# A change to a kernel

A Trainium2 kernel in Tile for eight cores. Each change is traced through the code before it is run; then its result is given, and at the end why.

## The inputs

From the reference program:

~~~python
D_MODEL = 2048
BATCH = 1
SEQ = 512
DEPTH = 2
GRID_W = 64
CTX_LEN = 256
HEAD_DIM = 128
Q_BLOCK = 128
ROPE_BASE = 10000.0
EPS = 1e-6
NEG_INF = -1e30
A_HEADS = 8
A_QK_DIM = 64
A_V_DIM = 128
B_HEADS = 8
B_KV_HEADS = 2
WINDOW = 128
NBAND = (WINDOW + Q_BLOCK - 1) // Q_BLOCK
PAD = NBAND * Q_BLOCK
BAND = (2 * NBAND + 1) * Q_BLOCK
C_HEADS = 8
C_KV_HEADS = 2
D_HEADS = 8
D_Q_RANK = 512
D_KV_RANK = 256
D_NOPE = 128
D_ROPE = 64
D_V = 128
A_Q = A_HEADS * 2 * A_QK_DIM
A_K = A_HEADS * 2 * A_QK_DIM
A_V = A_HEADS * A_V_DIM
A_IN = A_Q + A_K + A_V
B_Q = B_HEADS * HEAD_DIM
B_K = B_KV_HEADS * HEAD_DIM
B_V = B_KV_HEADS * HEAD_DIM
B_IN = B_Q + B_K + B_V
C_Q = C_HEADS * HEAD_DIM
C_K = C_KV_HEADS * HEAD_DIM
C_V = C_KV_HEADS * HEAD_DIM
C_IN = C_Q + C_K + C_V
D_IN = D_Q_RANK + D_KV_RANK + D_ROPE
MIX_WIDTH = A_HEADS * A_V_DIM + B_HEADS * HEAD_DIM
EVEN_IN = A_IN + B_IN + MIX_WIDTH
ODD_IN = C_IN + D_IN + MIX_WIDTH
N_EVEN = (DEPTH + 1) // 2
N_ODD = DEPTH // 2
def setup_float32(seed: int = 0) -> dict:
    key = jax.random.key(0)
    ks = jax.random.split(key, 23)
    n = lambda k, shape, s: jax.random.normal(k, shape, jnp.float32) * s
    gain = lambda k, shape: 1.0 + 0.02 * jax.random.normal(k, shape, jnp.float32)
    return {
        "x": n(ks[0], (BATCH, SEQ, D_MODEL), 1.0),
        "c": n(ks[1], (BATCH, D_MODEL), 1.0),
        "ctx": n(ks[2], (BATCH, CTX_LEN, D_MODEL), 1.0),
        "c_ctx": n(ks[3], (D_MODEL,), 1.0),
        "w_mod": n(ks[4], (DEPTH, D_MODEL, 3 * D_MODEL), 0.5 * D_MODEL ** -0.5),
        "b_mod": n(ks[5], (DEPTH, 3 * D_MODEL), 0.01),
        "norm_g": gain(ks[6], (DEPTH, D_MODEL)),
        "w_o": n(ks[7], (DEPTH, MIX_WIDTH, D_MODEL), MIX_WIDTH ** -0.5),
        "final_g": gain(ks[8], (D_MODEL,)),
        "e_w_in": n(ks[9], (N_EVEN, D_MODEL, EVEN_IN), D_MODEL ** -0.5),
        "a_lam_q1": n(ks[10], (N_EVEN, A_QK_DIM), 0.1),
        "a_lam_k1": n(ks[11], (N_EVEN, A_QK_DIM), 0.1),
        "a_lam_q2": n(ks[12], (N_EVEN, A_QK_DIM), 0.1),
        "a_lam_k2": n(ks[13], (N_EVEN, A_QK_DIM), 0.1),
        "a_sub_g": gain(ks[14], (N_EVEN, A_V_DIM)),
        "b_sink": n(ks[15], (N_EVEN, B_HEADS), 1.0),
        "o_w_in": n(ks[16], (N_ODD, D_MODEL, ODD_IN), D_MODEL ** -0.5),
        "c_q_g": gain(ks[17], (N_ODD, HEAD_DIM)),
        "c_k_g": gain(ks[18], (N_ODD, HEAD_DIM)),
        "d_q_a_g": gain(ks[19], (N_ODD, D_Q_RANK)),
        "d_kv_a_g": gain(ks[20], (N_ODD, D_KV_RANK)),
        "d_w_q_b": n(ks[21], (N_ODD, D_Q_RANK, D_HEADS * (D_NOPE + D_ROPE)), D_Q_RANK ** -0.5),
        "d_w_kv_b": n(ks[22], (N_ODD, D_KV_RANK, D_HEADS * (D_NOPE + D_V)), D_KV_RANK ** -0.5),
    }
def setup_float32(seed=0):
    import zlib
    import numpy as np
    out = dict(_drawn_inputs(seed))
    spreads = {}
    factors = {'b_mod': 8.0,
     'norm_g': 8.0,
     'final_g': 23.87,
     'a_lam_q1': 8.0,
     'a_lam_k1': 3.508,
     'a_lam_q2': 200.0,
     'a_lam_k2': 3.92,
     'a_sub_g': 8.0,
     'b_sink': 8.0,
     'c_q_g': 8.0,
     'c_k_g': 8.0,
     'd_q_a_g': 8.0,
     'd_kv_a_g': 8.0,
     'd_w_q_b': 5.155}
    for name, (base, spread) in spreads.items():
        noise = np.random.default_rng([zlib.crc32(name.encode()), seed]).standard_normal(out[name].shape)
        drawn = base * np.exp(spread * noise) if base else spread * noise
        out[name] = __import__('jax').numpy.asarray(drawn.astype(out[name].dtype))
    for name, factor in factors.items():
        out[name] = (out[name] * factor).astype(out[name].dtype)
    return out
def setup_inputs():
    return {k: jnp.asarray(v).astype(jnp.bfloat16) for k, v in setup_float32(0).items()}
~~~

## The kernel

This version passes the check below. Parts that the changes do not touch are left out, as marked.

~~~python
import math
import ml_dtypes
import numpy as np
import concourse.tile as tile
from concourse import bass, mybir
F32 = mybir.dt.float32
BF = mybir.dt.bfloat16
HF = mybir.dt.float16
ACT = mybir.ActivationFunctionType
ALU = mybir.AluOpType
AX = mybir.AxisListType
EPS = 1e-6
GROUPS = [list(range(8))]
MASKED = -1e30
def input_shard_spec():
    cores = ("core_a", "core_b", "hbm")
    return {
        "x": (None, None, cores),
        "ctx": (None, None, cores),
        "w_o": (None, None, cores),
        "norm_g": (None, cores),
        "final_g": (cores,),
    }
def _bc(a, d, n):
    shape = list(a.shape)
    shape[d] = n
    return a.broadcast_to(shape)
def _angles(dim):
    rows = 512 // 64
    row = np.repeat(np.arange(rows), 64).astype(np.float32)
    col = np.tile(np.arange(64), rows).astype(np.float32)
    n = dim // 4
    inv = (np.float32(10000.0) ** (-np.arange(n, dtype=np.float32) / np.float32(n))).astype(np.float32)
    ang = np.concatenate([row[:, None] * inv[None], col[:, None] * inv[None]], axis=-1)
    return np.cos(ang).astype(np.float32), np.sin(ang).astype(np.float32)
def _tables():
# ... lines 37 to 48 left out
    perm = np.zeros((128, 2, 128), np.float32)
    for i, h in enumerate((32, 64)):
        for m in range(128):
            if (m // h) % 2 == 0:
                perm[m + h, i, m] = -1.0
            else:
                perm[m - h, i, m] = 1.0
    return tT, perm, own.reshape(8 * 96, 192)
def kernel(tc, ins, outs):
# ... lines 58 to 77 left out
    with ExitStack() as es:
# ... lines 79 to 90 left out
        def order(*engines):
            manual.clear()
            manual.update(engines)
            region[0].__exit__(None, None, None)
            region[0] = tc.manual_schedule(engines={getattr(mybir.EngineType, e) for e in engines})
            region[0].__enter__()
        def scores():
            return psc.tile([128, 1024], F32, name="sc")
        def pj():
            return ppj.tile([128, 1024], F32, name="pj")
        def tps(dt=HF):
            return ptp.tile([128, 1024], dt, name="tps")
        def ops():
            return po.tile([128, 512], F32, name="ops")
        loads = []
        wait_load = mybir.DependencyInfo(mybir.DependencyClass.Sync, mybir.DependencyReason.DATA)
        def kslices(dst, src):
            return nc.sync.dma_start(out=dst, in_=src.rearrange("(k p) n -> p k n", p=128))
        def paced(dst, src):
            nk, n = dst.shape[1], dst.shape[2]
            step = nk if nk * n <= 1024 else max(2, 2048 // n)
            for k in range(0, nk, step):
                e = min(nk, k + step)
                i = kslices(dst[:, k:e, :], src[128 * k:128 * e, :])
                if len(loads) > 1:
                    tc.add_manual_dep(i.ins, loads[-2].ins.name, wait_load, reason="pace")
                loads.append(i)
        class Filler:
            def __init__(self):
                self.gens = []
                self.post = []
                self.clock = 0.0
                self.done = 0
            def add(self, *gens):
                self.gens.extend(gens)
            def later(self, us, fn):
                self.post.append([self.clock + us, fn])
            def spend(self, us):
                self.clock += us
                for p in list(self.post):
                    if p[0] <= self.clock:
                        self.post.remove(p)
                        p[1]()
            def step(self):
                try:
                    self.spend(next(self.gens[0]))
                except StopIteration:
                    self.gens.pop(0)
                    self.done += 1
            def run(self, us):
                end = self.clock + us
                while self.clock < end and self.gens:
                    self.step()
                self.spend(max(0.0, end - self.clock))
            def until(self, n):
                while self.done < n:
                    self.step()
            def drain(self):
                while self.gens:
                    self.step()
                while self.post:
                    self.spend(0.5)
        cvec = cp.tile([128, 2, 16], BF, name="cvec")
        nc.scalar.dma_start(out=cvec[:, 0, :], in_=ins["c"][0].rearrange("(p k) -> p k", k=16))
        nc.scalar.dma_start(out=cvec[:, 1, :], in_=ins["c_ctx"][:].rearrange("(p k) -> p k", k=16))
        identb = cp.tile([128, 128], BF, name="identb")
        nc.scalar.dma_start(out=identb[:], in_=ident_d[:])
        vrow = ap.tile([100, 128], BF, name="kvs")
        nc.scalar.dma_start(out=vrow[0:96, :], in_=ins["b_mod"][:].rearrange("l (t p) -> (l t) p", p=128))
        nc.scalar.dma_start(out=vrow[96:100, :], in_=ins["norm_g"][:].rearrange("l (t p) -> (l t) p", p=128))
        def load_wm(name, parts):
            t = wp.tile([128, 16, len(parts), 256], BF, name=name)
            for i, (l, sec) in enumerate(parts):
                nc.sync.dma_start(
                    out=t[:, :, i, :],
                    in_=ins["w_mod"][l][:, bass.ds(psp * 256 + 2048 * sec, 256)].rearrange("(p k) n -> p k n", k=16))
            return t
        xnat = ap.tile([128, 6, 256], BF, name="xnat")
# ... lines 169 to 172 left out
        W0a = wp.tile([128, 16, 4, 128], BF, name="t4")
        def load_a(s):
            kslices(W0a[:, :, s, :], w0[:, bass.ds(psp * 128 + 1024 * s, 128)])
        load_a(2)
        load_a(0)
        ident = cp.tile([128, 128], HF, name="ident")
        nc.vector.tensor_copy(ident[:], identb[:])
        identf = cp.tile([128, 128], F32, name="identf")
        nc.vector.tensor_copy(identf[:], identb[:])
        onesb = cp.tile([128, 1], HF, name="onesb")
        nc.vector.memset(onesb[:], 1.0)
        onesf = cp.tile([128, 128], F32, name="onesf")
        nc.vector.memset(onesf[:], 1.0)
        mhalf = cp.tile([128, 8], F32, name="mhalf")
        nc.vector.memset(mhalf[:], -0.5)
        def rsqrt(dst, src):
            n = src.shape[1]
            nc.gpsimd.tensor_tensor(out=dst, in0=src, in1=mhalf[0:src.shape[0], 0:n], op=ALU.pow)
        def block(outs_, n, stream=None):
            return tc.collective(replica_groups=GROUPS, shared_outs=outs_, sems=n, stream=stream)
        def bcast(cc, i, dst, src, pat="R p f -> S p R f"):
            inc = cc.remote_dma_broadcast_einops(dst, src, remote_sem=cc.sems[i], repeat=pat)
            cc.wait_inc(cc.sems[i], inc, acquire=[dst])
        def allgather(dst, src, stream=None):
            with block([dst], 1, stream) as cc:
                bcast(cc, 0, dst, src)
        cth = cp.tile([128, 2, 16], F32, name="cth")
# ... lines 200 to 202 left out
        cs = cp.tile([128, 16, 2, 2], HF, name="cs")
# ... lines 204 to 206 left out
        vT = cp.tile([128, 100], F32, name="vT")
        bm = cp.tile([128, 6, 2], F32, name="bm")
        def load_vT():
            t_ = tps(BF)
            nc.tensor.transpose(t_[:, 0:100], vrow[:], identb[0:100, 0:100])
            nc.vector.tensor_copy(vT[:], t_[:, 0:100])
            nc.vector.tensor_copy(bm[:], vT[:, 0:96].rearrange("p (a j) -> p a j", j=16)[:, :, bass.ds(pdve * 2, 2)])
        modT = cp.tile([128, 12, 2], F32, name="modT")
        def mod_mm(ps, c0, wm, i, t):
            for k in range(16):
                nc.tensor.matmul(ps[:, c0:c0 + 4], lhsT=wm[:, k, i, 128 * t:128 * t + 128],
                                 rhs=cs[:, k].rearrange("p h v -> p (h v)"), start=(k == 0), stop=(k == 15))
        def mod_fin(ps, c0, j):
            m = sp.tile([128, 4], F32, name="mod_s")
            nc.vector.tensor_copy(m[:], ps[:, c0:c0 + 4])
            nc.vector.scalar_tensor_tensor(out=modT[:, j, :], in0=m[:, 0:2], scalar=bm[:, (j // 6) * 3 + j % 3, (j // 3) % 2:(j // 3) % 2 + 1], in1=m[:, 2:4],
                                           op0=ALU.add, op1=ALU.add)
        acol = cp.tile([128, 2, 2, 2], F32, name="acol")
        def mod_cols(l, t):
            nc.vector.tensor_scalar(acol[:, l, t, :], modT[:, l * 6 + t * 3 + 1, :], 1.0,
                                    vT[:, 96 + 2 * l + t:97 + 2 * l + t], op0=ALU.add, op1=ALU.mult)
        xT = ap.tile([128, 2, 768], F32, name="xT")
        sq = ap.tile([128, 2, 768], HF, name="sq")
# ... lines 230 to 235 left out
        def stats_send(cc, i, got, n):
            ps = scores()
            for d0 in range(0, n, 512):
                d1 = min(n, d0 + 512)
                for t in range(2):
                    nc.tensor.matmul(ps[0:1, d0:d1], lhsT=onesb[:], rhs=sq[:, t, d0:d1], start=(t == 0), stop=(t == 1))
            row = tp.tile([1, 768], F32, name="gth", bufs=1)
            nc.scalar.copy(row[:, 0:n], ps[0:1, 0:n])
            bcast(cc, i, got[:, 0:n], row[:, 0:n], "R v f -> S (R v) f")
        def stats_got():
            return tp.tile([8, 768], F32, name="rowg", bufs=1)
        def stats_rstd(got, n):
            ps = ops()
            for j in range(n // 128):
                nc.tensor.matmul(ps[:, j:j + 1], lhsT=got[:, 128 * j:128 * j + 128], rhs=onesf[0:8, 0:1],
                                 start=True, stop=True)
            m = sp.tile([128, 8], F32, name="rs_m")
            nc.vector.tensor_scalar(m[:, 0:n // 128], ps[:, 0:n // 128], 256.0 / 2048, EPS, op0=ALU.mult, op1=ALU.add)
            r = sp.tile([128, 8], F32, name="rs_r")
            rsqrt(r[:, 0:n // 128], m[:, 0:n // 128])
            return r
        rb = ap.tile([128, 768], F32, name="rb")
        oc = cp.tile([98, 96], F32, name="oc")
        lh2 = cp.tile([98, 96], F32, name="lh2")
        def rstd_bcast(got):
            r = stats_rstd(got, 768)
            dg = tp.tile([128, 6, 128], F32, name="u")
# ... lines 263 to 268 left out
            rbo = tp.tile([98, 96], F32, name="rbo", bufs=1)
# ... lines 270 to 273 left out
        def new_hs(name):
            return ap.tile([128, 2, 770], HF, name=name)
        def put_h(hs, l, t):
            nc.vector.tensor_scalar(hs[:, t, 0:512], xT[:, t, 0:512], acol[:, l, t, 0:1], None, op0=ALU.mult)
            nc.scalar.activation(hs[:, t, 512:768], xT[:, t, 512:768], ACT.Copy, scale=acol[:, l, t, 1:2])
            nc.gpsimd.tensor_copy(hs[:, t, 768:770], modT[:, l * 6 + t * 3, :])
        def put_lo(lo, hs, l, t):
            for v, (a, b) in enumerate([(0, 512), (512, 768)]):
                nc.vector.scalar_tensor_tensor(out=lo[:, t, a:b], in0=xT[:, t, a:b], scalar=acol[:, l, t, v:v + 1],
                                               in1=hs[:, t, a:b], op0=ALU.mult, op1=ALU.subtract)
            nc.gpsimd.tensor_tensor(out=lo[:, t, 768:770], in0=modT[:, l * 6 + t * 3, :], in1=hs[:, t, 768:770],
                                    op=ALU.subtract)
# ... lines 286 to 289 left out
        hgs = [ap.tile([128, 8, 770], HF, name="big%d" % t) for t in range(2)]
        hlo = wp.tile([128, 2, 8, 770], HF, name="lo")
# ... lines 292 to 308 left out
        HI = [hgs[0][:], hgs[1][:]]
        LO = [hlo[:, 0], hlo[:, 1]]
        perm = cp.tile([128, 2, 128], F32, name="perm")
        nc.sync.dma_start(out=perm[:], in_=perm_d[:].rearrange("p (t n) -> p t n", t=2))
        townt = cp.tile([96, 192], F32, name="townt")
        nc.sync.dma_start(out=townt[:], in_=own_d[bass.ds(psp * 96, 96), :])
        nc.sync.dma_start(out=oc[:], in_=oc_d[:])
        lamv = cp.tile([128, 4, 64], BF, name="lamv")
        for i, nm in enumerate(["a_lam_q1", "a_lam_k1", "a_lam_q2", "a_lam_k2"]):
            nc.sync.dma_start(out=lamv[:, i, :], in_=_bc(ins[nm][0:1, :], 0, 128))
        sinkb = cp.tile([128, 1], BF, name="sinkb")
        nc.sync.dma_start(out=sinkb[:], in_=_bc(ins["b_sink"][0:1, bass.ds(psp, 1)], 0, 128))
        subg = cp.tile([128, 1], BF, name="subg")
        nc.sync.dma_start(out=subg[:], in_=ins["a_sub_g"][0].rearrange("(p o) -> p o", o=1))
        mask = cp.tile([128, 256], BF, name="mask")
        nc.sync.dma_start(out=mask[:], in_=mask_d[:])
        gqb = cp.tile([128, 1], BF, name="gqb")
        nc.sync.dma_start(out=gqb[:], in_=ins["c_q_g"][0].rearrange("(p o) -> p o", o=1))
        gk = cp.tile([96, 128], BF, name="gk")
        nc.sync.dma_start(out=gk[:], in_=_bc(ins["c_k_g"][0:1, :], 0, 96))
        gqa = cp.tile([96, 512], BF, name="gqa")
        nc.sync.dma_start(out=gqa[:], in_=_bc(ins["d_q_a_g"][0:1, :], 0, 96))
        gkva = cp.tile([96, 256], BF, name="gkva")
        nc.sync.dma_start(out=gkva[:], in_=_bc(ins["d_kv_a_g"][0:1, :], 0, 96))
        fg = cp.tile([128, 256], BF, name="fg")
        nc.sync.dma_start(out=fg[:], in_=_bc(ins["final_g"][:].rearrange("(o n) -> o n", o=1), 0, 128))
        tabT = cp.tile([128, 4, 512], F32, name="tabT")
# ... lines 336 to 340 left out
        W0g = wp.tile([128, 16, 2, 128], BF, name="t6")
# ... lines 342 to 345 left out
        W0v = wp.tile([128, 16, 256], BF, name="wo0")
        kslices(W0v[:], w0[:, 4352:4608])
        W0k = wp.tile([128, 16, 256], BF, name="t1")
# ... lines 349 to 351 left out
        def rope(dst, src, cos, sin, g, h):
            p = src.shape[0]
            ta = tp.tile([128, 256], F32, name="ropea", bufs=1)
            tb = tp.tile([128, 256], F32, name="ropeb", bufs=1)
# ... lines 356 to 364 left out
        def rope_mm(src, kind, p=128, ps=None):
            ps = ops() if ps is None else ps
            nc.tensor.matmul(ps[0:p, :], lhsT=perm[0:p, kind, 0:p], rhs=src, start=True, stop=True)
            return ps
        def ropeT(dst, src, ps, kind, p=128, scale=1.0):
            qc = tp.tile([128, 512], F32, name="rqc", bufs=1)
            qs = tp.tile([128, 512], F32, name="rqs", bufs=1)
            nc.vector.scalar_tensor_tensor(out=qc[0:p, :], in0=src, scalar=scale, in1=tabT[0:p, 2 * kind, :],
                                           op0=ALU.mult, op1=ALU.mult)
            nc.vector.scalar_tensor_tensor(out=qs[0:p, :], in0=ps[0:p, :], scalar=scale, in1=tabT[0:p, 2 * kind + 1, :],
                                           op0=ALU.mult, op1=ALU.mult)
            nc.gpsimd.tensor_tensor(out=dst, in0=qc[0:p, :], in1=qs[0:p, :], op=ALU.add)
        def project(s, parts, W, n):
            last = len(parts) - 1
            for i, h in enumerate(parts):
                for R in range(8):
                    a, z, k = (i == 0 and R == 0), (i == last and R == 7), 2 * R + i % 2
                    nc.tensor.matmul(s[:, 0:512], lhsT=W(k), rhs=h[:, R, 0:512], start=a, stop=z)
                    if n > 512:
                        nc.tensor.matmul(s[:, 512:n + 2], lhsT=W(k), rhs=h[:, R, 512:n + 2], start=a, stop=z)
                    else:
                        nc.tensor.matmul(s[:, 512:514], lhsT=W(k), rhs=h[:, R, 768:770], start=a, stop=z)
                    yield 0.4 if n > 512 else 0.28
        def denorm(s, n):
            bcols = sp.tile([128, 2], F32, name="bc")
            nc.vector.tensor_copy(bcols[:], s[:, n:n + 2])
            u = tp.tile([128, 768], F32, name="u")
            nc.vector.tensor_tensor(out=u[:, 0:n], in0=s[:, 0:n], in1=rb[:, 0:n], op=ALU.mult)
            nc.scalar.activation(u[:, 0:512], u[:, 0:512], ACT.Identity, bias=bcols[:, 0:1])
            if n > 512:
                nc.vector.tensor_scalar(u[:, 512:n], u[:, 512:n], bcols[:, 1:2], None, op0=ALU.add)
            return u
        fill = Filler()
        qkT = ap.tile([128, 3, 2, 768], HF, name="qkT")
        vA = ap.tile([128, 6, 128], HF, name="vA")
        gT = ap.tile([128, 2, 768], HF, name="gT")
        SB = 128 ** -0.5
        def gen_v():
            s = scores()
            yield from project(s, HI, lambda k: W0a[:, k, 2, :], 768)
            u = denorm(s, 768)
            raw = tp.tile([128, 768], HF, name="raw", bufs=1)
            nc.scalar.copy(raw[:], u[:])
            def post():
                t_ = tps()
                for j in range(6):
                    nc.tensor.transpose(t_[:, 128 * j:128 * j + 128], raw[:, 128 * j:128 * j + 128], ident[:])
                nc.scalar.copy(vA[:], t_[:, 0:768].rearrange("p (j n) -> p j n", n=128))
            fill.later(3.2, post)
        def gen_qk(pool, w, slot, kind, scale):
            s = pool()
            yield from project(s, HI + LO, lambda k: W0a[:, k, w, :], 768)
            u = denorm(s, 768)
            def post():
                ropeT(u[:, 0:512], u[:, 0:512], rope_mm(u[:, 0:512], kind), kind, scale=scale)
                nc.gpsimd.tensor_scalar(u[:, 512:768], u[:, 512:768], scale, None, op0=ALU.mult)
                nc.scalar.copy(qkT[:, slot, 0, :], u[:])
                nc.vector.tensor_tensor(out=qkT[:, slot, 1, :], in0=u[:], in1=qkT[:, slot, 0, :], op=ALU.subtract)
            fill.later(2.6, post)
        def gen_gate(W, h, hg, n):
            s = pj()
            yield from project(s, hg, lambda k: W[:, k, h, :], n)
            u = denorm(s, n)
            th = tp.tile([128, 768], HF, name="gth", bufs=1)
            nc.scalar.activation(th[:, 0:n], u[:, 0:n], ACT.Tanh, scale=0.5)
            nc.vector.scalar_tensor_tensor(out=gT[:, h, 0:n], in0=th[:, 0:n], scalar=1.0, in1=u[:, 0:n],
                                           op0=ALU.add, op1=ALU.mult)
        after = mybir.DependencyInfo(mybir.DependencyClass.NoSync, mybir.DependencyReason.DATA)
        def hold(i, prev, engine):
            if prev is not None and engine not in manual:
                tc.add_manual_dep(i.ins, prev.ins.name, after, reason="order")
        def own_slices(parts, name, prev=None):
            o = ap.tile([128, 2, 8, 98], HF, name=name)
            for t in range(2):
                for d, w, src in ((0, 64, bass.ds(pdve * 64, 64)), (64, 32, bass.ds(pdve * 32 + 512, 32)),
                                  (96, 2, slice(768, 770))):
                    i = nc.vector.tensor_copy(o[:, t, :, d:d + w], parts[t][:, :, src])
                    hold(i, prev, "DVE")
            return o
        kvg_t = []
        def gen_mod(i):
            l, sec = later[i]
            ps = ops()
            for t in range(2):
                mod_mm(ps, 4 * t, wml[i], 0, t)
            for t in range(2):
                mod_fin(ps, 4 * t, l * 6 + t * 3 + sec)
            if i == 3:
                for t in range(2):
                    mod_cols(1, t)
            yield 1.2
        def gen_own0():
            hi = own_slices(HI, "hown", lh2_0)
            lo = own_slices(LO, "hown2", lh2_0)
            s = pj()
            for i, h in enumerate((hi, lo)):
                for t in range(2):
                    for R in range(8):
                        nc.tensor.matmul(s[0:98, 0:256], lhsT=h[:, t, R, :], rhs=W0k[:, 2 * R + t, :],
                                         start=(i == t == R == 0), stop=(i == t == 1 and R == 7))
                        if R % 2:
                            yield 0.27
            for t in range(2):
                for R in range(8):
                    nc.tensor.matmul(s[0:98, 256:512], lhsT=hi[:, t, R, :], rhs=W0v[:, 2 * R + t, :],
                                     start=(t == R == 0), stop=(t == 1 and R == 7))
                    if R % 2:
                        yield 0.27
            ssb = tp.tile([128, 512], F32, name="rqc", bufs=1)
            nc.scalar.copy(ssb[0:98, :], s[0:98, 0:512])
            def post():
                ps = ops()
                nc.tensor.matmul(ps[0:96, :], lhsT=lh2[:], rhs=ssb[0:98, :], start=True, stop=True)
                kf = tp.tile([96, 256], F32, name="ckn", bufs=1)
                rope(kf[:].rearrange("p (g t f) -> p g t f", g=2, t=2),
                     ps[0:96, 0:256].rearrange("p (g t f) -> p g t f", g=2, t=2),
                     townt[:, 64:128], townt[:, 128:192], 2, 64)
                kvn = tp.tile([96, 768], HF, name="nat", bufs=1)
                nc.scalar.copy(kvn[:, 512:768], ps[0:96, 256:512])
                nc.scalar.copy(kvn[:, 0:256], kf[:])
                nc.vector.tensor_tensor(out=kvn[:, 256:512], in0=kf[:], in1=kvn[:, 0:256], op=ALU.subtract)
                def post2():
                    t_ = tps()
                    for j in range(6):
                        nc.tensor.transpose(t_[:, 96 * j:96 * j + 96], kvn[:, 128 * j:128 * j + 128], ident[0:96, 0:96])
                    kvs = ap.tile([128, 576], HF, name="kvs")
                    nc.scalar.copy(kvs[:], t_[:, 0:576])
                    kvg = ap.tile([128, 8, 576], HF, name="kvg")
                    kvg_t.append(kvg)
                    allgather(kvg[:], kvs[:], "kv")
                fill.later(5.5, post2)
            fill.later(1.0, post)
        ysrc = ap.tile([128, 2, 768], HF, name="hs")
        def softmax(s_view, n, sinkcol=None, scale=1.0):
            nm = sp.tile([128, 1], F32, name="nm")
            nc.vector.tensor_reduce(out=nm[:], in_=s_view, axis=AX.X if len(s_view.shape) == 2 else AX.XY,
                                    op=ALU.max, negate=True)
            if sinkcol is not None:
                nc.vector.tensor_scalar(nm[:], nm[:], sinkcol[:, 1:2], None, op0=ALU.min)
            if not isinstance(scale, float):
                nc.vector.tensor_scalar(nm[:], nm[:], scale, None, op0=ALU.mult)
            P = tp.tile([128, 768], HF, name="P", bufs=3)
            sm = sp.tile([128, 1], F32, name="sm")
            pv = P[:, 0:n]
            if len(s_view.shape) == 3:
                pv = pv.rearrange("p (a b) -> p a b", a=s_view.shape[1])
            nc.scalar.activation(pv, s_view, ACT.Exp, bias=nm[:], scale=scale, accum_out=sm[:])
            if sinkcol is not None:
                es_ = sp.tile([128, 1], F32, name="es_")
                nc.scalar.activation(es_[:], sinkcol[:, 0:1], ACT.Exp, bias=nm[:])
                nc.vector.tensor_tensor(out=sm[:], in0=sm[:], in1=es_[:], op=ALU.add)
            return P, sm
        flip = [0]
        def evac(dst, src):
            flip[0] ^= 1
            if flip[0]:
                nc.vector.tensor_copy(dst, src)
            else:
                nc.scalar.copy(dst, src)
        def put_y(ti, h, src, scal):
            return nc.vector.scalar_tensor_tensor(out=ysrc[:, h, 128 * ti:128 * ti + 128], in0=src, scalar=scal,
                                           in1=gT[:, h, 128 * ti:128 * ti + 128], op0=ALU.mult, op1=ALU.mult)
        def A_scores(ti):
            qc = slice(128 * ti, 128 * ti + 128)
            segs = [(0, 0, 512), (512, 512, 256)] if ti < 4 else [(0, 512, 256)]
            n = 768 if ti < 4 else 256
            ss = [scores(), scores()]
            for i, (a, b) in enumerate([(0, 0), (0, 1), (1, 0)]):
                for d0, k0, w in segs:
                    for m in range(2):
                        pr = slice(64 * m, 64 * m + 64)
                        nc.tensor.matmul(ss[m][:, d0:d0 + w], lhsT=qkT[pr, 0, a, qc], rhs=qkT[pr, 1, b, k0:k0 + w],
                                         start=(i == 0), stop=(i == 2))
            Ps = [softmax(ss[m][:, 0:n], n) for m in range(2)]
            def finish():
                (P1, s1), (P2, s2) = Ps
                r1 = sp.tile([128, 1], F32, name="r1")
                nc.vector.reciprocal(r1[:], s1[:])
                nc.vector.tensor_scalar(P1[:, 0:n], P1[:, 0:n], r1[:], kap[:, 1:2], op0=ALU.mult, op1=ALU.mult)
                r2 = sp.tile([128, 1], F32, name="r2")
                nc.vector.reciprocal(r2[:], s2[:])
                nc.vector.tensor_scalar(r2[:], r2[:], kap[:, 2:3], None, op0=ALU.mult)
                nc.vector.scalar_tensor_tensor(out=P1[:, 0:n], in0=P2[:, 0:n], scalar=r2[:], in1=P1[:, 0:n],
                                               op0=ALU.mult, op1=ALU.add)
                return P1, n
            return finish
        def p_transposes(P, n, kp, t_=None):
            nk = n // kp
            t_ = t_ or tps()
            PT = tp.tile([128, 1024], HF, name="PT")
            for j0, j1 in ((0, 4), (4, nk)):
                if j0 < j1:
                    for j in range(j0, j1):
                        nc.tensor.transpose(t_[0:kp, 128 * j:128 * j + 128], P[:, kp * j:kp * j + kp], ident[:])
                    evac(PT[0:kp, 128 * j0:128 * j1], t_[0:kp, 128 * j0:128 * j1])
            return PT, nk
        def A_values(ti, PT, nk):
            kt0 = 0 if ti < 4 else 4
            o = ops()
            for j in range(nk):
                nc.tensor.matmul(o[:, 0:128], lhsT=PT[:, 128 * j:128 * j + 128], rhs=vA[:, kt0 + j, :],
                                 start=(j == 0), stop=(j == nk - 1))
            junk = tp.tile([128, 128], HF, name="junk")
            ss = sp.tile([128, 1], F32, name="ss")
            nc.scalar.activation(junk[:], o[:, 0:128], ACT.Square, scale=0.0625, accum_out=ss[:])
            e = sp.tile([128, 1], F32, name="e")
            nc.vector.tensor_scalar(e[:], ss[:], 256.0 / 128, kap[:, 3:4], op0=ALU.mult, op1=ALU.add)
            rs = sp.tile([128, 1], F32, name="rs")
            rsqrt(rs[:], e[:])
            y = tp.tile([128, 128], HF, name="y")
            nc.vector.tensor_scalar(y[:], o[:, 0:128], rs[:], None, op0=ALU.mult)
            return y
        def A_out(ti, y):
            t2 = tps()
            nc.tensor.transpose(t2[:, 0:128], y[:], ident[:])
            return put_y(ti, 0, t2[:, 0:128], sg[:])
        v_last = [None]
        def v_out(o, PT, nk, kp, vparts):
            for j in range(nk):
                v_last[0] = nc.tensor.matmul(o, lhsT=vparts[j], rhs=PT[0:kp, 128 * j:128 * j + 128],
                                             start=(j == 0), stop=(j == nk - 1))
            return o
        head = pdve // 4
        kTB = ap.tile([128, 768], HF, name="kTB")
        kTBl = ap.tile([128, 768], HF, name="kTBl")
        vB = ap.tile([128, 6, 128], HF, name="vB")
        def B_keys():
            kvg0 = kvg_t[0][:]
            vTB = ap.tile([128, 768], HF, name="vTB")
            for dst, j0 in ((kTB, 0), (kTBl, 2), (vTB, 4)):
                for a, b, n, d in ((0, 512, 64, 0), (512, 768, 32, 64)):
                    nc.vector.tensor_copy(dst[:, a:b].rearrange("p (r n) -> p r n", n=n),
                                          kvg0[:, :, bass.ds(head * 96 + 96 * j0 + d, n)])
            t_ = tps()
            for j in range(6):
                nc.tensor.transpose(t_[:, 128 * j:128 * j + 128], vTB[:, 128 * j:128 * j + 128], ident[:])
            nc.scalar.copy(vB[:], t_[:, 0:768].rearrange("p (j n) -> p j n", n=128))
        fill.add(gen_v(), gen_qk(scores, 0, 0, 0, 0.125), gen_mod(0), gen_qk(scores, 1, 1, 0, 1.0), gen_mod(1),
                 gen_gate(W0g, 0, HI, 768), gen_own0(), gen_qk(pj, 3, 2, 1, SB), gen_mod(2), gen_gate(W0g, 1, HI, 768),
                 gen_mod(3))
        fill.run(4.0)
        lh2_0 = rstd_bcast(got0)
        order("PE", "SP", "Pool")
        fill.until(3)
        lamp = cp.tile([128, 2, 64], F32, name="lamp")
        lams = cp.tile([128, 2], F32, name="lams")
        for i in range(2):
            nc.vector.tensor_tensor(out=lamp[:, i, :], in0=lamv[:, 2 * i, :], in1=lamv[:, 2 * i + 1, :], op=ALU.mult)
        nc.vector.reduce_sum(out=lams[:], in_=lamp[:], axis=AX.X)
        lame = cp.tile([128, 2], F32, name="lame")
        nc.scalar.activation(lame[:], lams[:], ACT.Exp)
        nlam = cp.tile([128, 1], F32, name="nlam")
        nc.vector.tensor_tensor(out=nlam[:], in0=lame[:, 1:2], in1=lame[:, 0:1], op=ALU.subtract)
        nc.vector.tensor_scalar(nlam[:], nlam[:], -0.2, None, op0=ALU.add)
        sink = cp.tile([128, 2], F32, name="sink")
        nc.vector.tensor_copy(sink[:, 0:1], sinkb[:])
        nc.vector.tensor_scalar(sink[:, 1:2], sinkb[:], -1.0, None, op0=ALU.mult)
        kap = cp.tile([128, 4], F32, name="kap")
        nc.vector.tensor_scalar(kap[:, 0:1], nlam[:], -1.0, nlam[:], op0=ALU.mult, op1=ALU.max)
        nc.vector.tensor_scalar(kap[:, 0:1], kap[:, 0:1], 1.0, None, op0=ALU.add)
        nc.vector.reciprocal(kap[:, 1:2], kap[:, 0:1])
        nc.vector.tensor_tensor(out=kap[:, 2:3], in0=kap[:, 1:2], in1=nlam[:], op=ALU.mult)
        nc.vector.tensor_scalar(kap[:, 3:4], kap[:, 1:2], kap[:, 1:2], 128 * EPS, op0=ALU.mult, op1=ALU.mult)
        sg = cp.tile([128, 1], F32, name="sg")
        nc.vector.tensor_scalar(sg[:], subg[:], 0.8 * 0.5, None, op0=ALU.mult)
        fill.until(6)
        order("SP", "Pool")
        P = {0: A_scores(0)}
        fill.run(4.0)
        for ti in range(6):
            a, b, c = (3.0, 0.8, 1.8) if ti < 4 else (1.6, 0.8, 1.6)
            p = P.pop(ti)()
            if ti < 5:
                P[ti + 1] = A_scores(ti + 1)
                fill.spend(2.0 if ti < 3 else 0.7)
            fill.run(a)
            PT, nk = p_transposes(*p, 128)
            fill.run(b)
            y = A_values(ti, PT, nk)
            fill.run(c)
            A_last = A_out(ti, y)
            if ti == 4:
                B_keys()
        fill.drain()
        ygs = [ap.tile([128, 8, 768], HF, name="big%d" % h) for h in range(2)]
        yblock = block([ygs[0][:], ygs[1][:]], 2)
        cc = yblock.__enter__()
        bcast(cc, 0, ygs[0][:], ysrc[:, 0, :])
        w1 = ins["o_w_in"][0]
        W1b = wp.tile([128, 16, 384], BF, name="t4")
        W1x = wp.tile([128, 16, 832], BF, name="lo")
        paced(W1x[:, :, 0:512], w1[:, 1536:2048])
        paced(W1x[:, :, 512:832], w1[:, 2048:2368])
        paced(W1b[:, :, 128:384], w1[:, 1280:1536])
        paced(W1b[:, :, 0:128], w1[:, bass.ds(psp * 128, 128)])
        wo0 = wp.tile([128, 16, 256], BF, name="wo0")
        paced(wo0[:], ins["w_o"][0])
        W1g = wp.tile([128, 16, 2, 128], BF, name="t6")
        for s in range(2):
            paced(W1g[:, :, s, :], w1[:, bass.ds(psp * 128 + 2368 + 1024 * s, 128)])
        wqb = wp.tile([128, 4, 192], BF, name="wqb")
        paced(wqb[:], ins["d_w_q_b"][0][:, bass.ds(psp * 192, 192)])
        wkvb = wp.tile([128, 2, 256], BF, name="wkvb")
        paced(wkvb[:], ins["d_w_kv_b"][0][:, bass.ds(psp * 256, 256)])
        W1ck = wp.tile([128, 16, 256], BF, name="t1")
        paced(W1ck[:], w1[:, 1024:1280])
        def normalise(P, sm, n):
            def finish():
                r = sp.tile([128, 1], F32, name="rB")
                nc.vector.reciprocal(r[:], sm[:])
                nc.vector.tensor_scalar(P[:, 0:n], P[:, 0:n], r[:], None, op0=ALU.mult)
                return P, n
            return finish
        def B_scores(ti):
            qc = slice(128 * ti, 128 * ti + 128)
            s = scores()
            pairs = [(0, kTB), (0, kTBl), (1, kTB)]
            if ti < 4:
                a, b = max(0, ti - 1), min(4, ti + 2)
                tiles = list(range(a, b)) + [4, 5]
                for j, kt in enumerate(tiles):
                    edge = kt < 4 and kt != ti
                    for i, (q, kk) in enumerate(pairs):
                        nc.tensor.matmul(s[:, 128 * j:128 * j + 128], lhsT=qkT[:, 2, q, qc],
                                         rhs=kk[:, 128 * kt:128 * kt + 128], start=(i == 0), stop=(i == 2 and not edge))
                    if edge:
                        mk = mask[:, 0:128] if kt < ti else mask[:, 128:256]
                        nc.tensor.matmul(s[:, 128 * j:128 * j + 128], lhsT=identb[:], rhs=mk, start=False, stop=True)
            else:
                tiles = [4, 5]
                for i, (q, kk) in enumerate(pairs):
                    nc.tensor.matmul(s[:, 0:256], lhsT=qkT[:, 2, q, qc], rhs=kk[:, 512:768], start=(i == 0), stop=(i == 2))
            n = 128 * len(tiles)
            P, sm = softmax(s[:, 0:n], n, sink)
            return normalise(P, sm, n), tiles
        def gen_oproj(s, wo, yg, half, t, n, first, last):
            for R in range(8):
                i = 8 * half + R
                for d0 in range(0, n, 512):
                    d1 = min(n, d0 + 512)
                    hold(nc.tensor.matmul(s[:, d0:d1], lhsT=wo[:, i, 128 * t:128 * t + 128], rhs=yg[:, R, d0:d1],
                                          start=(i == first), stop=(i == last)), v_last[0], "PE")
                yield n / 1950
        def add_x(s, t):
            for v, (a, b) in enumerate([(0, 512), (512, 768)]):
                nc.vector.scalar_tensor_tensor(out=xT[:, t, a:b], in0=s[:, a:b], scalar=modT[:, 3 * t + 2, v:v + 1],
                                               in1=xT[:, t, a:b], op0=ALU.mult, op1=ALU.add)
        def gen_half0():
            for t in range(2):
                s = pj()
                yield from gen_oproj(s, wo0, ygs[0], 0, t, 768, 0, 7)
                add_x(s, t)
        P = {0: B_scores(0), 1: B_scores(1)}
        p = P[0][0]()
        tB = tps()
        fill.add(gen_half0())
        for ti in range(6):
            tiles = P.pop(ti)[1]
            PT, nk = p_transposes(*p, 128, tB)
            if ti < 5:
                p = P[ti + 1][0]()
            if ti < 4:
                P[ti + 2] = B_scores(ti + 2)
            if ti >= 3:
                fill.run(1.2)
            if ti in (0, 4):
                oB = ops()
            o = v_out(oB[:, 128 * (ti % 4):128 * (ti % 4) + 128], PT, nk, 128, [vB[:, kt, :] for kt in tiles])
            put_y(ti, 1, o, 0.5)
        bcast(cc, 1, ygs[1][:], ysrc[:, 1, :])
        yblock.__exit__(None, None, None)
        fill.drain()
        order("SP", "Pool")
        so = [pj(), scores()]
        for t in range(2):
            for _ in gen_oproj(so[t], wo0, ygs[1], 1, t, 768, 8, 15):
                pass
        hs = new_hs("hown")
        got1 = stats_got()
        hgs = []
        for t in range(2):
            add_x(so[t], t)
            put_h(hs, 1, t)
            nc.scalar.activation(sq[:, t, :], xT[:, t, :], ACT.Square, scale=0.0625)
            hgs.append(ap.tile([128, 8, 770], HF, name="big%d" % t))
            with block([hgs[t][:]] + ([got1[:]] if t else []), 1 + t, "h%d" % t) as cc:
                bcast(cc, 0, hgs[t][:], hs[:, t, :])
                if t:
                    stats_send(cc, 1, got1, 768)
        HI = [hgs[0][:], hgs[1][:]]
        hown = own_slices(HI, "hown2")
        sA, sB = scores(), scores()
        own_parts = [(sB, 0, 256, lambda k: W1ck[:, k, :]), (sB, 256, 512, lambda k: W1b[:, k, 128:384]),
                     (sA, 0, 512, lambda k: W1x[:, k, 0:512]), (sA, 512, 832, lambda k: W1x[:, k, 512:832])]
        def own_mm(part, ts):
            ps, a, b, W = own_parts[part]
            for t in ts:
                for R in range(8):
                    nc.tensor.matmul(ps[0:98, a:b], lhsT=hown[:, t, R, :], rhs=W(2 * R + t),
                                     start=(t == R == 0), stop=(t == 1 and R == 7))
        for part, ts in ((0, [0]), (2, [0]), (3, [0]), (0, [1]), (1, [0, 1]), (2, [1])):
            own_mm(part, ts)
        rstd_bcast(got1)
        lh2h = cp.tile([98, 96], HF, name="lh2h")
        nc.vector.tensor_copy(lh2h[:], lh2[:])
        own_mm(3, [1])
        ssb = tp.tile([98, 1344], HF, name="u")
        own_done = nc.scalar.copy(ssb[:, 0:512], sB[0:98, 0:512])
        nc.vector.tensor_copy(ssb[:, 512:1344], sA[0:98, 0:832])
        gqc = cp.tile([128, 1], F32, name="gqc")
        nc.vector.tensor_copy(gqc[:], gqb[:])
        def gen_cq():
            s = pj()
            yield from project(s, HI, lambda k: W1b[:, k, 0:128], 512)
            u = denorm(s, 512)
            qsq = tp.tile([128, 512], HF, name="gth", bufs=1)
            nc.scalar.activation(qsq[:], u[:, 0:512], ACT.Square, scale=0.0625)
            nc.vector.tensor_scalar(u[:, 0:512], u[:, 0:512], gqc[:], None, op0=ALU.mult)
            def post():
                ropeT(qTC, u[:, 0:512], rope_mm(u[:, 0:512], 1), 1)
                pst = ops()
                for ti in range(4):
                    nc.tensor.matmul(pst[:, ti:ti + 1], lhsT=qsq[:, 128 * ti:128 * ti + 128], rhs=onesb[:],
                                     start=True, stop=True)
                stq = sp.tile([128, 4], F32, name="stq")
                nc.vector.tensor_scalar(stq[:], pst[:, 0:4], 256.0, 128 * EPS, op0=ALU.mult, op1=ALU.add)
                rsqrt(rq[:], stq[:])
            fill.later(2.6, post)
        rq = cp.tile([128, 4], F32, name="rq")
        q1T = ap.tile([128, 3, 768], HF, name="qkT")
        qTC, qTD, qpT = q1T[:, 0, 0:512], q1T[:, 1, 0:512], q1T[0:64, 2, 0:512]
        gT = ap.tile([128, 2, 768], HF, name="gT")
        fill.add(gen_cq(), gen_gate(W1g, 0, HI, 512), gen_gate(W1g, 1, HI, 512))
        fill.run(1.7)
        nc.tensor.matmul(sB[0:96, 0:512], lhsT=lh2h[:], rhs=ssb[:, 0:512], start=True, stop=True)
        nc.tensor.matmul(sA[0:96, 0:512], lhsT=lh2h[:], rhs=ssb[:, 512:1024], start=True, stop=True)
        nc.tensor.matmul(sA[0:96, 512:832], lhsT=lh2h[:], rhs=ssb[:, 1024:1344], start=True, stop=True)
        pq, pk, pc = sA[:, 0:512], sA[:, 512:832], sB
        st = sp.tile([96, 4], F32, name="st")
        jk = tp.tile([96, 512], HF, name="gth", bufs=1)
        nc.scalar.activation(jk[:], pq[0:96, :], ACT.Square, scale=512 ** -0.5, accum_out=st[:, 0:1])
        nc.scalar.activation(jk[:, 0:256], pk[0:96, 0:256], ACT.Square, scale=256 ** -0.5, accum_out=st[:, 1:2])
        for h in range(2):
            nc.scalar.activation(jk[:, 0:128], pc[0:96, 128 * h:128 * h + 128], ACT.Square, scale=128 ** -0.5,
                                 accum_out=st[:, 2 + h:3 + h])
        nc.vector.tensor_scalar(st[:], st[:], EPS, None, op0=ALU.add)
        rst = sp.tile([96, 4], F32, name="rst")
        rsqrt(rst[:], st[:])
        nat = tp.tile([96, 1344], HF, name="nat", bufs=1)
        nc.vector.scalar_tensor_tensor(out=nat[:, 0:512], in0=pq[0:96, :], scalar=rst[:, 0:1], in1=gqa[:],
                                       op0=ALU.mult, op1=ALU.mult)
        nc.vector.scalar_tensor_tensor(out=nat[:, 512:768], in0=pk[0:96, 0:256], scalar=rst[:, 1:2], in1=gkva[:],
                                       op0=ALU.mult, op1=ALU.mult)
        ckn = tp.tile([96, 256], F32, name="ckn", bufs=1)
        for h in range(2):
            nc.vector.scalar_tensor_tensor(out=ckn[:, 128 * h:128 * h + 128], in0=pc[0:96, 128 * h:128 * h + 128],
                                           scalar=rst[:, 2 + h:3 + h], in1=gk[:], op0=ALU.mult, op1=ALU.mult)
# ... lines 822 to 824 left out
        rope(nat[:, 1280:1344].rearrange("p (g t f) -> p g t f", g=1, t=2),
             pk[0:96, 256:320].rearrange("p (g t f) -> p g t f", g=1, t=2), townt[:, 0:32], townt[:, 32:64], 1, 32)
        fill.run(2.8)
        t_ = tps()
        for j in range(4):
            nc.tensor.transpose(t_[:, 96 * j:96 * j + 96], nat[:, 768 + 128 * j:896 + 128 * j], ident[0:96, 0:96])
        kvs1 = ap.tile([128, 384], HF, name="kvs")
        nc.scalar.copy(kvs1[:], t_[:, 0:384])
        kvg1 = ap.tile([128, 8, 384], HF, name="kvgc")
        kvg = ap.tile([128, 8, 544], HF, name="kvg")
# ... lines 835 to 844 left out
        kvs2 = ap.tile([128, 544], HF, name="kvs2")
# ... lines 846 to 849 left out
        lat.__exit__(None, None, None)
        fill.drain()
        kTC = ap.tile([128, 768], HF, name="kTB")
        vTC = ap.tile([128, 768], HF, name="vTB")
        for dst, c0 in ((kTC, 0), (vTC, 192)):
            nc.vector.tensor_copy(dst[:].rearrange("p (r n) -> p r n", n=96), kvg1[:, :, bass.ds(head * 96 + c0, 96)])
        vC = ap.tile([96, 8, 128], HF, name="vA")
# ... lines 857 to 860 left out
        SD = 192 ** -0.5
        kTD = ap.tile([128, 8, 96], HF, name="kTD")
        vD = ap.tile([96, 8, 128], HF, name="vB")
        def gen_D():
# ... lines 865 to 873 left out
            praw = tp.tile([128, 768], F32, name="u")
# ... lines 875 to 895 left out
        ysrc1 = ap.tile([128, 2, 512], HF, name="hs")
        def put_y1(ti, h, src):
            nc.vector.scalar_tensor_tensor(
                out=ysrc1[:, h, 128 * ti:128 * ti + 128], in0=src, scalar=0.5,
                in1=gT[:, h, 128 * ti:128 * ti + 128], op0=ALU.mult, op1=ALU.mult)
        def C_scores(ti):
            s = scores()
            for d0, w in ((0, 512), (512, 256)):
                nc.tensor.matmul(s[:, d0:d0 + w], lhsT=qTC[:, 128 * ti:128 * ti + 128], rhs=kTC[:, d0:d0 + w],
                                 start=True, stop=True)
            return normalise(*softmax(s[:, 0:768], 768, scale=rq[:, ti:ti + 1]), 768)
        def D_scores(ti):
# ... lines 908 to 914 left out
            nm = sp.tile([128, 1], F32, name="nm")
            nc.vector.tensor_reduce(out=nm[:], in_=sv, axis=AX.XY, op=ALU.max, negate=True)
            nc.vector.tensor_scalar(nm[:], nm[:], SD, None, op0=ALU.mult)
            P = tp.tile([128, 768], HF, name="P", bufs=3)
            sm = sp.tile([128, 1], F32, name="sm")
# ... lines 920 to 922 left out
        wo1 = wp.tile([128, 16, 256], BF, name="wo0")
        wo1_load = kslices(wo1[:], ins["w_o"][1])
        tc.add_manual_dep(wo1_load.ins, own_done.ins.name, wait_load, reason="pace")
        yg1 = [ap.tile([128, 8, 512], HF, name="big%d" % h) for h in range(2)]
        got2 = stats_got()
        fin = wp.tile([128, 2, 8, 512], BF, name="lo")
        last = block([yg1[0][:], yg1[1][:], got2[:], fin[:]], 5)
        cc = last.__enter__()
        fill.add(gen_D())
        steps = [(C_scores, vC, 0, t) for t in range(4)] + [(D_scores, vD, 1, t) for t in range(4)]
        order("SP", "Pool")
        P = {0: C_scores(0)}
        fill.run(1)
        P[1] = C_scores(1)
        p = P.pop(0)()
        tC = tps()
        for i, (f, v, h, ti) in enumerate(steps):
            if i == 2:
                fill.drain()
                s = pj()
                so = [s[:, 0:512], s[:, 512:1024]]
            PT, nk = p_transposes(*p, 96, tC)
            if i < 7:
                p = P.pop(i + 1)()
            if i < 6:
                P[i + 2] = steps[i + 2][0](steps[i + 2][3])
            fill.run(2.0 if i < 4 else 1.0)
            if ti == 0:
                oC = ops()
            o = v_out(oC[:, 128 * ti:128 * ti + 128], PT, nk, 96, [v[:, R, :] for R in range(8)])
            put_y1(ti, h, o)
            if i == 3:
                bcast(cc, 0, yg1[0][:], ysrc1[:, 0, :])
            if i == 5:
                fill.add(*[gen_oproj(so[t], wo1, yg1[0], 0, t, 512, 0, 15) for t in range(2)])
        bcast(cc, 1, yg1[1][:], ysrc1[:, 1, :])
        fill.drain()
        order("SP", "Pool")
        for t in range(2):
            for _ in gen_oproj(so[t], wo1, yg1[1], 1, t, 512, 0, 15):
                pass
        x2 = ap.tile([128, 2, 512], F32, name="kvg")
# ... lines 965 to 971 left out
        for ti in range(4):
# ... lines 973 to 975 left out
        ob = ap.tile([128, 4, 256], BF, name="xnat")
        for ti in range(4):
# ... lines 978 to 983 left out
        for h in range(2):
            finv = fin[:, h].rearrange("p r (t n) -> p r t n", t=2)
            for t in range(2):
                ti = 2 * h + t
                eng = nc.sync if t == 0 else nc.scalar
                eng.dma_start(out=out[0, 128 * ti:128 * ti + 128, :].rearrange("p (r n) -> p r n", r=8),
                              in_=finv[:, :, t, :])
        region[0].__exit__(None, None, None)
~~~

## The check

Each version is built for the chip and then run in the instruction-level simulator with its race detector on. The run must end, and the outputs must be finite and agree with the reference within bounds. A version can fail by a data race, a semaphore race, a deadlock, NaN or inf, wrong values, a read of memory that it has not written, or a refusal by the build. The simulator fills memory that was never written with NaN and refuses most reads of bytes that still belong to an earlier tile. Tile gives a tile its slot at its first write; tiles of one tag take their slots in the order in which the code first writes them, while other ready work may be reordered; a deadlock over slots is found when the kernel is built.

## Change 1, to the kernel above

~~~diff
--- before.py
+++ after.py
@@ -629,21 +629,22 @@
         nc.vector.tensor_scalar(sg[:], subg[:], 0.8 * 0.5, None, op0=ALU.mult)
         fill.until(6)
         order("SP", "Pool")
-        P = {0: A_scores(0)}
+        seq = [0, 4, 1, 5, 2, 3]
+        nxt = A_scores(seq[0])
         fill.run(4.0)
-        for ti in range(6):
+        for i, ti in enumerate(seq):
             a, b, c = (3.0, 0.8, 1.8) if ti < 4 else (1.6, 0.8, 1.6)
-            p = P.pop(ti)()
-            if ti < 5:
-                P[ti + 1] = A_scores(ti + 1)
-                fill.spend(2.0 if ti < 3 else 0.7)
+            p = nxt()
+            if i < 5:
+                nxt = A_scores(seq[i + 1])
+                fill.spend(2.0 if seq[i + 1] < 4 else 0.7)
             fill.run(a)
             PT, nk = p_transposes(*p, 128)
             fill.run(b)
             y = A_values(ti, PT, nk)
             fill.run(c)
             A_last = A_out(ti, y)
-            if ti == 4:
+            if i == 4:
                 B_keys()
         fill.drain()
         ygs = [ap.tile([128, 8, 768], HF, name="big%d" % h) for h in range(2)]
~~~

### Trace

1. The diff is one hunk in the A loop.
   - `seq = [0, 4, 1, 5, 2, 3]` replaces the trip order 0..5. The dict `P` becomes a single closure `nxt`.
   - `fill.spend` now depends on `seq[i + 1]` instead of `ti`.
   - `B_keys()` moves from `ti == 4` to `i == 4`; both are the fifth trip.
   - Touched, among others: tags `sc`, `P` (bufs=3), `PT`, `tps`, `nm`, `sm`; columns of `qkT`, `vA`, `gT`, `ysrc`; the filler clock. No new tag, shape, semaphore or operand kind.

2. Closures. Does overwriting `nxt` before use lose a tile? `p = nxt()` runs before `nxt = A_scores(seq[i + 1])`, and `finish` binds its own `Ps` and `n`. On trip 5, `i < 5` is false and nothing is prefetched. Every tile is scored and finished once, so this closes.

3. Operands of the early context tile. `A_scores(4)` reads `qkT[pr, 0, a, 512:640]` and keys 512:768. The posts of the two `gen_qk` generators write all 768 columns of slots 0 and 1 (`nc.scalar.copy(qkT[:, slot, 0, :], u[:])` and the subtract). The second of them is the fourth generator. After it come `gen_mod(1)` at 1.2 us and `gen_gate` at 16 x 0.4 = 6.4 us, which exceed its 2.6 us delay before `fill.until(6)` returns. `vA` is earlier still. `gT[:, 0]` is written across 0:768 by the sixth generator. All producers precede the loop.

4. Is `kvg_t[0]` filled when `B_keys` is called?
   - `gen_own0` is the seventh generator: 24 yields x 0.27 = 6.48 us, then `later(1.0, post)`, then `later(5.5, post2)`. That is about 13 us plus step granularity after `until(6)`.
   - Old clock at the call: 4.0 + 4 x 5.6 + 4.0 + (3 x 2.0 + 2 x 0.7) = 37.8 us.
   - New: 4.0 + 3 x 5.6 + 2 x 4.0 + (0.7 + 2.0 + 0.7 + 2.0 + 2.0) = 36.2 us.
   - The append comes well before the call, so no index error. `fill.drain()` still finishes whatever generators remain.

5. `ysrc` columns. `put_y(ti, 0, ...)` writes `128 * ti` columns by tile number, so the six writes cover 0:768 in another order. The broadcast `bcast(cc, 0, ygs[0][:], ysrc[:, 0, :])` comes after all of them, so it closes.

6. `p_transposes` with a context tile. For `ti >= 4`, n = 256 and `nk = n // kp` = 2. The loop is `for j0, j1 in ((0, 4), (4, nk))`. The first pair is not bounded by `nk`, so j runs 0, 1, 2, 3, and the transposes read `P[:, 0:512]`. The second pair is (4, 2) and is skipped. Then `evac(PT[0:kp, 0:512], t_[0:kp, 0:512])` copies all four blocks.
   Who writes `P[:, 256:512]` for such a tile? `softmax` writes `pv = P[:, 0:n]`, columns 0:256. `finish` writes `P1[:, 0:n]`, again 0:256. Nothing writes 256:512 under this tile.

7. That over-read also exists in the passing order, so what did it meet there? Tag `P` gets two tiles per trip. Before tile 4 there were eight tiles (ti 0..3), each 768 wide, over three slots. With slots in rotation, tile 4's `P1` is the ninth, slot 2, last filled over 0:768 by ti 2's second tile. The leftover bytes were finite, initialised values in a slot the new tile had taken over at its first write. The printed fact that this version passes means those leftovers were not refused. Blocks 2 and 3 of `PT` were then ignored, because `A_values` loops over `range(nk)` = 0, 1.

8. Same read in the new order. Allocations of `P`:
   - #0 and #1: ti 0's `P1` and `P2`, 768 columns, slots 0 and 1.
   - #2: ti 4's `P1`, 256 columns. Slot 2 has been free from the start.
   - #3: ti 4's `P2`, also 256 columns.
   Did anything write slot 2 before? Tag `P` is allocated in `softmax` and `D_scores`. The first softmax call is `A_scores(0)`, and `D_scores` comes much later. So with the third allocation on the third slot, `P[:, 256:512]` has never been written on that slot and holds the NaN fill. On trip 1, `p_transposes(*p, 128)` reads it with `P[:, kp * j:kp * j + kp]` for j = 2, 3.

9. Could #2 land on a used slot? ti 0's `P2` may be released once its `finish` completes on VectorE, and the choice among free slots is not in the printed lines. Reusing slot 1 while slot 2 stands untouched would leave the bytes finite. Tile ti 5's `P1` is #6; in rotation it takes slot 0, which ti 0 filled over 768 columns, so only ti 4 is exposed there. The outcome therefore depends on the pool taking the unused third slot, which is the ordinary course.

10. Does the bad data spread? Each transpose writes its own 128 columns of `t_`, and the value matmuls read `PT` blocks 0 and 1 only, so `ysrc` stays finite. The defect is the read itself, with NaN passing into `t_`.

11. PSUM and slot order. Two `scores()` tiles per trip, one `tps` for `PT` and one for `t2`, one `ops`: the same count and sequence per trip as before. `tps` is written 0:512 before `evac` reads 0:512. No cycle over slots is introduced by the permutation, and each `P` pair is finished before the next pair is traced.

12. Weighing. Operands, filler timing and output columns close. One fault stands: the second trip's transposes read columns 256:512 of a `P` slot that no 768-wide tile has used yet. The old order hid this behind eight full-width tiles. It is likely rather than certain, given the slot choice. The forecast is a read of never-written memory, met before any NaN could be judged in an output.

Verdict before the run: it reads memory that it has not written, or goes out of bounds (chance of passing: 17 in 100).

### Result

The version produced NaN or inf.

~~~text
concourse.bass_interp.WorkerFailure: Worker process crashed during simulation: 1 (exit code 1), 2 (exit code 1), 3 (exit code 1), 4 (exit code 1), 5 (exit code 1), 6 (exit code 1), 7 (exit code 1), 8 (exit code 1)
Worker 1 raised bass_rust.NonfiniteError: tps_978 has 32768 nan elements, 50%
(The other workers' errors are in this exception's `raised`, and on stderr.)
~~~

## Trying a fix

Steps 6 and 8 found this. The message's `tps_978` is the transpose tile: 32768 NaN elements are 128 x 256, blocks 2 and 3, exactly 50% of the 128 x 512 that `evac` reads. The first pair must stop at `nk`, which also serves the B loop.

~~~diff
--- before.py
+++ after.py
@@ -553,5 +553,5 @@
             t_ = t_ or tps()
             PT = tp.tile([128, 1024], HF, name="PT")
-            for j0, j1 in ((0, 4), (4, nk)):
+            for j0, j1 in ((0, min(4, nk)), (4, nk)):
                 if j0 < j1:
                     for j in range(j0, j1):
~~~

With `nk` = 2 the transposes and the copy cover columns 0:256, all written by the softmax, and both `A_values` and `v_out` consume only `nk` blocks. For `nk` of 4, 5 or 8 nothing changes, and `evac` is still called once for a context tile, so `flip` keeps its sequence. No tile is added. What remains is a second fault in the new order that the NaN hid, such as timing around `kvg`; step 4 makes that unlikely. Chance of passing: 91 in 100.

The patched version passed the check.

The pass confirms the bound: at `nk` = 2 neither the transposes nor `evac` touch unwritten columns. It does not show which slot the pool chose, and the patched version was not run on a chip. The patch cures the fault, adds no ordering and keeps the whole new trip order. The forecast leaves out `nk` = 6 of the wide A tiles, which is unchanged too.

## Why change 1 failed

The rule is that a consumer should read only the columns that were written for its own tile. Other columns hold whatever the slot held before, and the simulator fills memory that was never written with NaN. Before the change, four 768-wide pairs had filled each slot of tag `P` with finite values before a context tile came. On a chip the extra read should not change the output, because `A_values` loops over `range(nk)` and blocks 2 and 3 of `PT` are never used (not run).

The trace in hindsight. The forecast was right about the faulty read. The last sentence of step 12 and the verdict named the wrong kind of failure: the simulator let the transposes run and reported NaN in the `tps` tile, not a read of unwritten memory. Steps 6 and 8 decided it and hold. The recount of step 4 holds as well: 37.8 and 36.2 us on the filler clock. Step 9 left open which free slot the pool picks; the failure shows that a context tile's `P1` sat on a slot with unwritten columns, and in rotation that tile is ti 4's. Step 10 already placed the NaN in `t_`. Its claim that `ysrc` stays finite was not reached by the failing run, and the patched version, which no longer makes the read, does not test it.

To carry over. When a change reorders tiles of different widths through a rotating pool, compare the columns each consumer reads with the columns its own tile wrote. A fixed loop bound may have been reading finite leftovers that the old order supplied.
